# A change to a kernel

A Trainium2 kernel in Tile. Each change is traced through the code before it is run; then its result is given, and at the end why.

## The inputs

From the reference program:

~~~python
D_MODEL = 1024
BATCH = 1
SEQ = 1024
DEPTH = 2
N_MIXERS = 2
RWKV_HEAD = 64
RWKV_HEADS = D_MODEL // RWKV_HEAD
DECAY_LORA = 64
AAA_LORA = 64
MV_LORA = 32
GATE_LORA = 160
GN_EPS = 64e-5
N_RWKV_BRANCHES = 6
ATT_HEADS = 16
QK_HEAD = 64
V_HEAD = 64
Q_LORA = 256
KV_LORA = 128
IDX_HEADS = 8
IDX_DIM = 64
TOPK_MAX = 256
Q_BLOCK = 128
DSA_IN = Q_LORA + KV_LORA + IDX_DIM + IDX_HEADS
REL_BUCKETS = 32
REL_MAX_DIST = 128
D_FF = 2816
CONV_W = 3
DN_ALPHA = (2 * DEPTH) ** 0.25
DN_BETA = (8 * DEPTH) ** -0.25
LN_EPS = 1e-5
kernel_name = "hybrid_rwkv7_dsa_convffn_deepnorm"
~~~

The reference program's inputs, by name, type and shape:

~~~text
x: float32 [1, 1024, 1024]
ln_g: float32 [2, 2, 1024]
ln_b: float32 [2, 2, 1024]
rwkv_mix: float32 [1, 6, 1024]
rwkv_w_rkv: float32 [1, 3, 1024, 1024]
rwkv_w0: float32 [1, 1024]
rwkv_w1: float32 [1, 1024, 64]
rwkv_w2: float32 [1, 64, 1024]
rwkv_a0: float32 [1, 1024]
rwkv_a1: float32 [1, 1024, 64]
rwkv_a2: float32 [1, 64, 1024]
rwkv_v0: float32 [0, 1024]
rwkv_v1: float32 [0, 1024, 32]
rwkv_v2: float32 [0, 32, 1024]
rwkv_g1: float32 [1, 1024, 160]
rwkv_g2: float32 [1, 160, 1024]
rwkv_k_k: float32 [1, 1024]
rwkv_k_a: float32 [1, 1024]
rwkv_r_k: float32 [1, 16, 64]
rwkv_lnx_g: float32 [1, 1024]
rwkv_lnx_b: float32 [1, 1024]
rwkv_w_o: float32 [1, 1024, 1024]
dsa_w_in: float32 [1, 1024, 456]
dsa_q_norm_g: float32 [1, 256]
dsa_kv_norm_g: float32 [1, 128]
dsa_w_uq: float32 [1, 256, 1024]
dsa_w_uk: float32 [1, 16, 64, 128]
dsa_w_uv: float32 [1, 16, 128, 64]
dsa_w_qidx: float32 [1, 256, 512]
dsa_kidx_g: float32 [1, 64]
dsa_kidx_b: float32 [1, 64]
dsa_w_o: float32 [1, 1024, 1024]
rel_bias: float32 [32, 16]
ffn_w_up: float32 [2, 1024, 5632]
ffn_conv_w: float32 [2, 3, 5632]
ffn_conv_b: float32 [2, 5632]
ffn_w_down: float32 [2, 2816, 1024]
~~~

## The kernel

This version passes the check below. Parts that the changes do not touch are left out, as marked.

~~~python
import math
from contextlib import ExitStack, nullcontext
import concourse.bass as bass
import concourse.tile as tile
from concourse import mybir
F32 = mybir.dt.float32
F32R = mybir.dt.float32r
BF16 = mybir.dt.bfloat16
AF = mybir.ActivationFunctionType
ALU = mybir.AluOpType
AX = mybir.AxisListType
D = 1024
T = 1024
KT = 8
E05 = math.exp(-0.5)
ALPHA = 4.0 ** 0.25
LN_EPS = 1e-5
GN_EPS = 64e-5
F_FF = 2816
NF = F_FF // 128
V_MIX, V_W0, V_A0, V_KK, V_KA, V_RK = 0, 48, 56, 64, 72, 80
V_CW, V_CB = 88, 88 + 2 * 3 * 44
V_END = V_CB + 2 * 44
B_LG, B_LB, B_LN = 0, 1, 2
class Ctx:
    pass
class Rows:
    def __init__(self, pool, name):
        self.tiles = [pool.tile([128, D], F32, name=f"{name}_{i}") for i in range(8)]
    def __getitem__(self, idx):
        r, c = idx if isinstance(idx, tuple) else (idx, slice(None))
        return self.tiles[r.start // 128][:, c]
def f32(ap):
    return ap.bitcast(F32)
def split(k, raw, hi, lo, hi_eng="a", lo_eng="p"):
    nc = k.nc
    if hi_eng == "a":
        nc.scalar.copy(hi, raw)
    elif hi_eng == "v":
        nc.vector.tensor_copy(hi, raw)
    else:
        nc.gpsimd.tensor_scalar(hi, raw, 1.0, 0.0, ALU.mult, ALU.add)
    eng = nc.vector if lo_eng == "v" else nc.gpsimd
    eng.tensor_tensor(lo, raw, f32(hi), ALU.subtract)
def mm3(k, ps, lhs, rhs, start, stop, **kw):
    mm = k.nc.tensor.matmul
    mm(ps, lhs[0], rhs[0], start=start, stop=False, **kw)
    mm(ps, lhs[0], rhs[1], start=False, stop=False, **kw)
    mm(ps, lhs[1], rhs[0], start=False, stop=stop, **kw)
def rstd_of(k, pool, var, n, eps, scale=1.0, tag="rs"):
    nc = k.nc
    ve = pool.tile([128, n], F32, name="ve", tag=tag + "v", bufs=2)
    nc.vector.tensor_scalar(ve, var, scale, eps, ALU.mult, ALU.add)
    rs = pool.tile([128, n], F32, name="rs", tag=tag + "r", bufs=2)
    nc.gpsimd.tensor_tensor(rs, ve, k.mhalf[:, :n], ALU.pow)
    return rs
def layer_norm_rows(k, pool, res, g, b, out, eng="pp", sums=None, junk=None):
    nc = k.nc
    def tiny(name, n=1):
        return pool.tile([128, n], F32, name=name, tag=name, bufs=2)
    ve, rs, nm = tiny("lnve"), tiny("lnrs"), tiny("lnnm")
    if sums is None:
        st, mv = tiny("lnst", 12), tiny("lnmv", 2)
# ... lines 64 to 84 left out
def load_rows(k, pool, idx, tag, bufs):
    t = pool.tile([128, D], F32, name=f"row{idx}", tag=tag, bufs=bufs)
    k.nc.sync.dma_start(t, k.bvec[idx : idx + 1, :].to_broadcast([128, D]))
    return t
def wsplit(k, u, ap, n=512, lo_eng="v", raw=None):
    raw = (raw or u)("wr")[:, :n]
    lo, hi = u("wl", F32R)[:, :n], u("wh", F32R)[:, :n]
    k.nc.sync.dma_start(raw, ap)
    split(k, raw, hi, lo, "a", lo_eng)
    return hi, lo
def out_z(k, acc, Z, z, g):
    zt = [z(tt, g) for tt in range(4)]
    for i in range(4):
        pt = acc("zt")
        for tt in range(4):
            k.nc.tensor.transpose(pt[:, tt * 128 : (tt + 1) * 128], zt[tt][:, i * 128 : (i + 1) * 128], k.ident)
        split(k, pt, Z[:, 0, i], Z[:, 1, i], "a", "v")
    return Z
def residual(k, r, src, row, ch, ps):
    k.nc.sync.dma_start(r, src[row : row + 128, ch * 512 : (ch + 1) * 512])
    k.nc.vector.scalar_tensor_tensor(r, r, ALPHA, ps, ALU.mult, ALU.add)
def norm_store(k, pool, r, lnw, dst, row, eng="pp", **kw):
    layer_norm_rows(k, pool, r, *lnw, r, eng, **kw)
    for ch in range(2):
        k.nc.sync.dma_start(dst[row : row + 128, ch * 512 : (ch + 1) * 512], r[ch])
# ... lines 110 to 130 left out
    def w_of(kt, ch, u, lo_eng):
        return wsplit(k, u, w_ap[kt * 128 : (kt + 1) * 128, ch * 512 : (ch + 1) * 512], lo_eng=lo_eng, raw=raw)
    def part(tt, ch, kt, w):
        Zk = Z[kt // 4][:, :, kt % 4, tt * 128 : tt * 128 + 128]
        mm3(k, a[tt, ch], (Zk[:, 0], Zk[:, 1]), w, kt == 0, kt == KT - 1)
# ... lines 136 to 163 left out
def run(gen, n=1 << 30):
    for _ in range(n):
        if next(gen, gen) is gen:
            return
def interleave(main, n, *sides):
    done = [0] * len(sides)
    for i, _ in enumerate(main):
        for j, (side, m) in enumerate(sides):
            want = min(m, -(-m * (i + 1) // n))
            run(side, want - done[j])
            done[j] = want
    for side, m in sides:
        run(side)
def chain(*gens):
    for g in gens:
        yield from g
def once(f, *args):
    f(*args)
    yield
class Pools:
    def __init__(self, tc):
        self.tc, self.open = tc, {}
    def add(self, name, **kw):
        cm = self.tc.tile_pool(name=name, bufs=1, reuse_waits="tile", **kw)
        pool = cm.__enter__()
        self.open[id(pool)] = cm
        return pool
    def psum(self, name, **kw):
        return self.add(name, space=bass.MemoryType.PSUM, **kw)
    def close(self, *pools):
        for p in pools:
            self.open.pop(id(p)).__exit__(None, None, None)
CFG = {'order': 'k0 r0 a0 A0 v0 x1 l0 l1 x0 d0 b0 i0 w0 W0 r1 d1', 'da': 'p', 'db': 'p', 'kk': 'p', 'uv': 'a', 'go': 'v', 'gz': 'p', 'wr': 'pppv', 'wk': 'vp', 'wv': 'pv', 'xl': 'ppp', 'xp': 'vppppppp', 'p1': 'q0 w q5 i4 t1 at i5', 'n1': 27, 'n2a': 26, 'n2b': 19, 'n3': 20, 'n4': 12, 'qp': 2, 'lag': 2, 'cm': 'pppp', 'phc': 'aaaa', 'olc': 'a', 'qm': 'av', 'quq': 'p', 'quk': 'v', 'sh': 16, 'tc': 'a', 'kve': 'a', 'cB': 'a', 'cU': 'a', 'cY': 'a', 'cV': 'aaaa', 'cR': 'aaaa', 'cT': 'a', 'cM': 'a', 'cUV': 'v', 'sq': 'a', 'kkE': 'a', 'pfl': 'n', 'l2': 'v', 'l1': 'v', 'wo0': 'vppvppvp', 'wl': 'ppvv', 'wl2': 'v', 'wl3': 'vv', 'gz2': 'v', 'yq': 'a', 'pfo': 0, 'pf0': 0, 'pf1': 1, 'pf2': 2, 'dwo0': 'pppppppp', 'dwl': 'vvvv', 'dwl2': 'v', 'dwl3': 'vv', 'tke': 'av', 'rt': 'f2 l0 z f0 f1 p0 p2 l1 f3 p1 p3 p4 l2 l4 l5 l3', 'dt': 'l0 a z l1 p0 p4 p2 p3 p1 l5 l2 l3 l4', 'eT1': 'pvpvvvpv', 'eT3': 'pvpvpppv', 'fs0': 'x0 x1 y1 y0 x2 y2 x3 y3 r0 r1 u0 r3 u3 r2 u4 u6 u2 u7 u5 u1', 'fs1': 'x0 y0 x1 x3 y1 x2 y2 r0 u0 y3 r1 r2 u1 r3 u3 u4 u2 u5 u6 u7', 'eT2': 'vvvvvvvv', 'e22': 'vvvvvvvv', 'eR': 'vvvvvvvv', 'tkp': 'vv', 'kvs': 1, 'ln0': 'pp', 'ln1': 'vv', 'ln2': 'pppppppv', 'ln3': 'pppppppv', 'ln4': ['pp', 'pp'], 'gl': 2, 'ga': '0g1g', 'dl0': 'pppppvppp'}
CP = lambda k, n: k.nc.vector.tensor_copy if n == "v" else k.nc.scalar.copy
def rwkv(k, src, dst):
    nc, tc = k.nc, k.tc
    E = lambda n: nc.vector if CFG[n] == "v" else nc.gpsimd
    pools = Pools(tc)
    P_, M_ = pools.add("rw", side="left"), pools.add("rwm", side="left")
    PS = pools.psum("rwps")
    DR = k.dram
    zs = Rows(DR, "zs")
    gsc = DR.tile([2, 160, 512], F32, name="gsc")
    def u(name, dt=F32):
        return P_.tile([128, 512], dt, name=name, tag="u", bufs=k.NU)
    def t(name, dt=F32):
        return M_.tile([128, 512], dt, name=name, tag="t", bufs=5)
    def w4(name, shape):
        return P_.tile(shape, F32, name=name, tag="w", bufs=1)
    def acc(name):
        return PS.tile([128, 512], F32, name=name, tag="acc", bufs=4)
    def mi(name):
        return PS.tile([128, 512], F32, name=name, tag="mi", bufs=1)
    def ud(name):
        return PS.tile([128, 512], F32, name=name, tag="ud", bufs=1)
    def stp(name):
        return PS.tile([128, 512], F32, name=name, tag="st", bufs=2)
    maskA = M_.tile([128, 128], F32, name="maskA")
    nc.sync.dma_start(maskA, k.c_maskA)
    selB = M_.tile([40, 4, 128], F32R, name="selB")
# ... lines 224 to 226 left out
    bsel = M_.tile([128, 2], F32, name="bsel")
    nc.sync.dma_start(bsel, k.c_bsel)
    smask = M_.tile([128, 512], F32, name="smask")
    nc.vector.memset(smask, 1.0)
    nc.vector.memset(smask.rearrange("p (c i) -> p c i", i=64)[:, :, 0:1], 0.0)
    omka = M_.tile([128, 8], F32, name="omka")
    nc.vector.tensor_scalar(omka, k.vec[:, V_KA : V_KA + 8], -1.0, 1.0, ALU.mult, ALU.add)
    omm = M_.tile([128, 48], F32, name="omm")
    nc.vector.tensor_scalar(omm, k.vec[:, V_MIX : V_MIX + 48], -1.0, 1.0, ALU.mult, ALU.add)
    SB = [M_.tile([128, 4, 2, 64], F32, name=f"S{g}") for g in range(2)]
    for z in SB:
        nc.gpsimd.memset(z, 0.0)
    halo = M_.tile([128, 8], F32, name="halo")
    nc.gpsimd.memset(halo, 0.0)
    st = {}
    un = {}
    def load_x(hf):
        xT = P_.tile([128, 8, 513], F32, name="xT", tag="xT", bufs=1)
# ... lines 245 to 261 left out
        st[hf] = dict(xT=xT)
    def mixed(hf, kt, n, xx=None, eng="p"):
        xT = st[hf]["xT"]
        xm, lo, hi = t("xm"), u("xml", F32R), u("xmh", F32R)
        c = V_MIX + 8 * n + kt
        mix = k.vec[:, c : c + 1]
        if xx is not None:
            nc.vector.scalar_tensor_tensor(xm, xx, mix, xT[:, kt, 1:513], ALU.mult, ALU.add)
        else:
            nc.scalar.activation(xm, xT[:, kt, 1:513], AF.Copy, scale=omm[:, c - V_MIX : c - V_MIX + 1])
            nc.vector.scalar_tensor_tensor(xm, xT[:, kt, 0:512], mix, xm, ALU.mult, ALU.add)
        split(k, xm, hi, lo, "a", eng)
        return hi, lo
    def wtile(ap, n=512, lo_eng="v"):
        return wsplit(k, u, ap, n, lo_eng, raw)
    def raw(name):
        return P_.tile([128, 512], F32, name=name, tag="raw", bufs=3)
    def lora1(hf):
# ... lines 280 to 290 left out
        hw = M_.tile([128, 512], F32R, name="hw", tag="hw", bufs=1)
# ... lines 292 to 295 left out
        ha = M_.tile([128, 512], F32R, name="ha", tag="ha", bufs=1)
# ... lines 297 to 305 left out
        st[hf].update(hw=hw, ha=ha)
    ahead = {}
    PF = [CFG['pf0'], CFG['pf1'], CFG['pf2']]
    def operands(hf, n, g, kt):
        w = wtile(
            k.w_rkv[n, kt * 128 : (kt + 1) * 128, g * 512 : (g + 1) * 512],
            lo_eng=(p_ := CFG[("wr", "wk", "wv")[n]])[kt % len(p_)],
        )
        return w, mixed(hf, kt, n, None, CFG["xp"][kt])
    def prefetch(hf, n, g, m):
        for kt in range(m):
            ahead[hf, n, g, kt] = operands(hf, n, g, kt)
    def proj(hf, n, g, token_major):
        a = [acc("pa") for _ in range(4)]
        for kt in range(KT):
            w, xm = ahead.pop((hf, n, g, kt), None) or operands(hf, n, g, kt)
            f, e = kt == 0, kt == KT - 1
            for m in range(4):
                sl = slice(m * 128, (m + 1) * 128)
                if token_major:
                    mm3(k, a[m], (xm[0][:, sl], xm[1][:, sl]), w, f, e)
                else:
                    mm3(k, a[m], (w[0][:, sl], w[1][:, sl]), xm, f, e)
        return a
    def vproj(hf, g):
        a = proj(hf, 2, g, True)
        if g == 0 and CFG["pfl"] == "n":
            prefetch(hf, 0, 1, PF[0])
        v = un[hf, g]["v"] = []
        for tt in range(4):
            v.append(M_.tile([128, 512], F32, name="v", tag="v", bufs=4))
            CP(k, CFG["cV"][tt])(v[tt], a[tt])
    def slot(ap, x):
        return ap.rearrange("p (c x i) -> p c x i", x=2, i=64)[:, :, x, :]
    def v2(ap):
        return ap.rearrange("p (c i) -> p c i", i=64)
    def lora2(hf, g):
        h_ = st[hf]
        AR = P_.tile([128, 4, 1024], F32, name="AR", tag="AR", bufs=2)
# ... lines 345 to 360 left out
    def decays(hf, g):
        s = un[hf, g]
        AR, sg = s["AR"], s["sg"]
        BK = P_.tile([128, 4, 1024], F32, name="BK", tag="BK", bufs=1)
        PC = M_.tile([128, 4, 8], F32, name="PC", tag="PC", bufs=2)
# ... lines 366 to 383 left out
    def head_sums(ps, src_, i):
        for tt in range(4):
            nc.tensor.matmul(
                ps[:, tt, 2 * i : 2 * i + 2], src_[:, tt * 128 : (tt + 1) * 128], bsel, start=True, stop=True
            )
    def kproj(hf, g):
        s = un[hf, g]
        AR, BK = s["AR"], s["BK"]
# ... lines 392 to 412 left out
        rn = M_.tile([128, 4, 8], F32, name="rn", tag="rn", bufs=1)
# ... lines 414 to 418 left out
        rnb = M_.tile([40, 512], F32R, name="rnb", tag="rnb", bufs=1)
# ... lines 420 to 426 left out
    def bonus(hf, g):
        s = un[hf, g]
        AR, BK = s["AR"], s["BK"]
        bon = M_.tile([128, 4, 8], F32, name="bon", tag="bon", bufs=2)
# ... lines 431 to 442 left out
    def rproj(hf, g):
        AR = un[hf, g]["AR"]
        a = proj(hf, 0, g, False)
        prefetch(hf, 1, g, PF[1])
        for i in range(4):
            CP(k, CFG["cR"][i])(slot(AR[:, i], 1), v2(a[i]))
    def prep(hf, g, half):
        s = un[hf, g]
        AR, BK = s["AR"], s["BK"]
        if half == 0:
            s["MA"], s["B"] = [], []
        for c in range(4 * half, 4 * half + 4):
            cs = slice(128 * c, 128 * c + 128)
            if c % 4 == 0:
                MA = M_.tile([128, 4, 8, 128], F32, name="MA", tag="MA", bufs=2)
# ... lines 458 to 468 left out
            B = M_.tile([128, 4, 128], F32, name="B", tag="B", bufs=8)
# ... lines 470 to 474 left out
    def invert(hf, g):
        s = un[hf, g]
        Ln = [m.rearrange("p c a i -> p (c a) i") for m in s["MA"]]
        Lt = P_.tile([128, 32, 32], F32, name="Lt", tag="Lt", bufs=1)
# ... lines 479 to 484 left out
        tmp = M_.tile([128, 256], F32, name="ltmp")
# ... lines 486 to 496 left out
        for sub in range(2):
            L = Ln[sub]
            TX = w4("TX", [128, 32, 32])
# ... lines 500 to 518 left out
    def uv_fill(hf, g, c):
        s = un[hf, g]
        if c == 0:
            s["UV"] = []
            s["lgb"] = [M_.tile([128, 512], F32, name=n, tag=n, bufs=1) for n in ("lg", "lb")]
# ... lines 524 to 528 left out
        UV = M_.tile([128, 8, 64], F32, name="UV", tag="UV", bufs=2)
# ... lines 530 to 537 left out
    def wkv(hf, g, c):
        s = un[hf, g]
        MA, B, AR = s["MA"][c // 4][:, c % 4], s["B"][c], s["AR"]
        q, tt = c % 2, c // 2
        if q == 0:
            s["y"] = M_.tile([128, 512], F32, name="y", tag="y", bufs=2)
        S = SB[g]
        UV = s["UV"].pop(0) if c else uv_fill(hf, g, 0)
# ... lines 546 to 556 left out
        U0 = M_.tile([128, 8, 64], F32, name="U0", tag="U0", bufs=1)
        CP(k, CFG["cU"])(U0[64:], sp[:64])
        ups = PS.tile([128, 8, 64], F32, name="ups", tag="ud", bufs=1)
# ... lines 560 to 562 left out
        dps = PS.tile([128, 4, 64], F32, name="dps", tag="ud", bufs=1)
# ... lines 564 to 567 left out
        for h in range(2):
            hs = slice(64 * h, 64 * h + 64)
            nc.vector.tensor_tensor(S[hs, :, h], S[hs, :, h], dps[hs], ALU.add)
            last = nc.vector.tensor_tensor(
                S[hs, :, h], S[hs, :, h], s["PC"][hs, :, c : c + 1].to_broadcast([64, 4, 64]), ALU.mult
            )
        for i in range(8):
            r0 = 64 if i == 0 else 0
            nc.tensor.matmul(
                sp[64:, i], MA[r0:, i, 64:], UV[r0:, i], start=False, stop=True, skip_group_check=True
            )
# ... lines 579 to 585 left out
    def gnorm(hf, g, tt):
# ... lines 587 to 589 left out
        mu = M_.tile([128, 8], F32, name="mu", tag="gnm", bufs=3)
        nc.vector.tensor_reduce(mu, y3, AX.X, ALU.add)
        nc.vector.tensor_scalar(mu, mu, -1.0 / 64, None, ALU.mult)
        nc.vector.tensor_tensor(y3, y3, mu[:, :, None].to_broadcast([128, 8, 64]), ALU.add)
        sq = M_.tile([128, 512], F32, name="ysq", tag="tg", bufs=1)
        if CFG["yq"] == "a":
# ... lines 596 to 598 left out
        vs = M_.tile([128, 8], F32, name="vs", tag="gvs", bufs=3)
        nc.vector.tensor_reduce(vs, sq.rearrange("p (a v) -> p a v", v=64), AX.X, ALU.add)
        s["gn"] = y, rstd_of(k, M_, vs, 8, GN_EPS, 1.0 / 64, tag="gn")
    def gnorm_out(hf, g, tt, after):
        s = un[hf, g]
        y, rs = s["gn"]
        y3 = y.rearrange("p (a v) -> p a v", v=64)
        z = s["v"][tt]
        with tc.issue_after(after.ins) if after is not None else nullcontext():
            nc.vector.tensor_tensor(y3, y3, rs[:, :, None].to_broadcast([128, 8, 64]), ALU.mult)
            E("go").tensor_tensor(y, y, s["lgb"][0], ALU.mult)
            E("gz").tensor_tensor(z, z, y, ALU.add)
        row = (hf * 4 + tt) * 128
        nc.sync.dma_start(zs[row : row + 128, 512 * g : 512 * g + 512], z)
    def post(hf):
# ... lines 614 to 624 left out
        def z(tt, g, acc=acc):
# ... lines 626 to 638 left out
            mm3(k, gp, (gh[:, tsl], gl[:, tsl]), (g2h, g2l), True, False)
            nc.tensor.matmul(gp, gs[:, tsl], g2s, start=False, stop=True)
            nc.vector.tensor_tensor(zt, zt, gp, ALU.mult)
            return zt
        def prep_z(g, tag, bufs, acc=acc):
            Z = P_.tile([128, 2, 4, 512], F32R, name="Z", tag=tag, bufs=bufs)
            return out_z(k, acc, Z, lambda tt, g: z(tt, g, acc), g)
        lnw = lambda: [load_rows(k, P_, B_LN + i, t_, 1) for i, t_ in enumerate(("w", "Lt"))]
        def res():
            if hf and k.rows:
                r = k.rows()
                return [r[:, :512], r[:, 512:]]
            return [u("res"), u("res")]
        def finish(Z):
# ... lines 653 to 656 left out
            def wlate(name, dt=F32):
                if not spare:
                    room = P_.tile([128, 8, 512], F32R, name="wl", tag="AR", bufs=2)
                    spare.extend(room[:, i] for i in range(8))
                return spare.pop(0)
            return out_proj_last(
                k, P_, u, raw, acc, lambda name: first.pop(0)(name), wlate, 8, res, Z, k.w_wo, src, dst, hf, lnw
            )
        return prep_z, finish
# ... lines 666 to 709 left out
STRASSEN = {"11": "11", "12": "21", "S2": "T2", "S1": "T1", "S3": "T3", "S4": "22", "22": "T4"}
def ffn(k, layer, src, dst):
# ... lines 712 to 714 left out
    P_ = pools.add(f"ffp{layer}", side=near)
    L_ = N_ = None
    bufs = {"P": (3, 12), "L": (4, 0), "N": (0, 6)} if layer == 0 else {"P": (2, 12), "L": (5, 0), "N": (0, 7)}
    hd = [k.dram.tile([2, 128, T], F32, name=f"hd{layer}_{i}") for i in range(NF // 2)]
    def t4(name, dt=F32, pool=None, shape=(128, 1024)):
        pool = pool or P_
        return pool.tile(list(shape), dt, name=name, tag="t", bufs=bufs["P" if pool is P_ else "N"][1])
    def big(name, pool, shape=(128, 2, 4, 512), dt=F32R):
        return pool.tile(list(shape), dt, name=name, tag="big", bufs=bufs["P" if pool is P_ else "L"][0])
    def sm(name):
        return N_.tile([128, 2, 512], F32, name=name, tag="sm", bufs=3)
    def sub(o, a, b, eng=None):
        (eng or nc.vector).tensor_tensor(o, a, b, ALU.subtract)
    X, raws = {}, {}
    def eng(n):
        return nc.vector if n == "v" else nc.gpsimd
    def x_T(tt, ps):
        pool = P_ if tt < 4 else L_
        xr = xrs.pop(tt, None)
        if xr is None:
            xr = t4(f"xr{tt}")
# ... lines 736 to 741 left out
        for g in range(2):
            pt = ps()
            for i in range(4):
                kt = 4 * g + i
                nc.tensor.transpose(pt[:, i * 128 : (i + 1) * 128], xr[:, kt * 128 : (kt + 1) * 128], k.ident)
            pv.append(pt.rearrange("p (a b) -> p a b", a=4))
        def put(n, v, lo_eng):
            split(k, v, X[n][:, 0, :, sl], X[n][:, 1, :, sl], "a", lo_eng)
        if tt < 4:
            raws[tt] = t4("raw", shape=(128, 2, 4, 128))
            for g, n in enumerate(("11", "21")):
                put(n, pv[g], "v")
                nc.gpsimd.tensor_tensor(
                    raws[tt][:, g], f32(X[n][:, 0, :, sl]), f32(X[n][:, 1, :, sl]), ALU.add
                )
# ... lines 757 to 768 left out
    def x_rest(tt):
        sl = slice(128 * tt, 128 * tt + 128)
        for i, n in enumerate(("T3", "T4")):
            split(k, raws[tt][:, i], X[n][:, 0, :, sl], X[n][:, 1, :, sl], "a", CFG["eT3"][4 * layer + tt])
    W = {}
    def w_load(f, pool=None):
        W[f] = {}
        for j, c in enumerate((f, NF + f)):
            wr = t4("wr", pool=pool)
            nc.sync.dma_start(
                wr.rearrange("p (a b) -> p a b", a=8),
                k.w_up[layer].rearrange("(a p) c -> p a c", p=128)[:, :, c * 128 : (c + 1) * 128],
            )
            for i in range(2):
                W[f][f"{j + 1}{i + 1}"] = wr[:, 512 * i : 512 * i + 512]
# ... lines 784 to 799 left out
    def w_mm(ps, f, n, x, start, stop):
        o = W[f].pop("o" + n)
        for kt in range(4):
            cs = slice(128 * kt, 128 * kt + 128)
            mm3(
                k, ps, (o[:, 0, cs], o[:, 1, cs]), (X[x][:, 0, kt], X[x][:, 1, kt]), start and kt == 0,
                stop and kt == 3, skip_group_check=True,
            )
    P = {}
    def bank(name, pool=None):
        return (pool or PX).tile([128, 512], F32, name=name, tag="b", bufs=4)
# ... lines 811 to 844 left out
    def gated(f):
        u = P.pop(f)["u"]
        gate, val = conv(u[0], f), conv(u[1], NF + f)
        nc.scalar.activation(gate, gate, AF.Silu)
        nc.vector.tensor_tensor(val, val, gate, ALU.mult)
        nc.sync.dma_start(hd[f // 2][f % 2], val)
# ... lines 851 to 854 left out
        def row():
            r = xrs[4 + len(xrs)] = t4("xr")
            return r
# ... lines 858 to 861 left out
    for tt in range(4):
        if psum:
            run(x_T(tt, lambda: psum("pt")))
        yield
    k.rows = None
    L_, N_ = pools.add(f"ffl{layer}", side=far), pools.add(f"ffn{layer}", side=far)
    PX, PY = pools.psum(f"ffpx{layer}", side="left"), pools.psum(f"ffpy{layer}", side="right")
    if not psum:
        for tt in range(4):
            run(x_T(tt, lambda: bank("pt")))
        for n in ("11", "12"):
            w_op(0, n)
# ... lines 874 to 879 left out
    def x_part(o):
        if o == "r":
            return x_rest(rest.pop(0))
        if o == "y":
            return run(half.pop(0))
        half.append(x_T(more.pop(0), lambda: bank("pt", two[0])))
        run(half[-1], 1)
        two.reverse()
# ... lines 888 to 892 left out
    AHEAD = 4
# ... lines 894 to 916 left out
    NPAIR = NF // 2
# ... lines 918 to 921 left out
    acc = []
    R = {}
    def d_load(p):
        r = R[p] = dict(raw=big("raw", P_ if p in in_P else L_, (128, 8, 512), F32))
        raw = r["raw"]
        nc.sync.dma_start(raw[:, 0:4].rearrange("p (f a) c -> p f (a c)", f=2), hd[p].rearrange("f p c -> p f c"))
        nc.sync.dma_start(
            raw[:, 4:8].rearrange("p (f a) c -> p f (a c)", f=2),
            k.w_down[layer, p * 256 : (p + 1) * 256, :].rearrange("(f p) c -> p f c", p=128),
        )
# ... lines 932 to 950 left out
        at = {"11": slice(0, 5, 4), "12": slice(2, 7, 4), "S3": slice(1, 6, 4), "S4": slice(2, 8, 5), "22": slice(3, 7, 3)}
        split(k, raw[:, at[n]] if n in at else r["q"], hi, lo, "a", lo_eng)
    def add_to(hf, tt, ch, ps, first):
        o = acc[hf][:, tt, 512 * ch : 512 * ch + 512]
        nc.vector.scalar_tensor_tensor(o, o, ALPHA if first else 1.0, ps, ALU.mult, ALU.add)
    B_ = {}
# ... lines 957 to 981 left out
    def d_ops(j):
        if j < len(dsteps) and j not in done:
            done.add(j)
            gi, n = dsteps[j]
            for i, p in enumerate(groups[gi]):
                d_op(p, n, N_ if i == 2 else P_, CFG["dl0"][3 * j + i] if j < 3 else "v" if i == 2 and n in ("11", "12", "S4") else "p")
    hs = []
    def tail_op(f):
        if layer == 1 and f == NF - 1:
            room = [t4("to", F32R, N_) for _ in range(4)]
        else:
            room = big("to", L_, (128, 4, 1024))
            room = [room[:, i] for i in range(4)]
        for i, ap in enumerate((hd[f // 2][f % 2], k.w_down[layer, f * 128 : (f + 1) * 128, :])):
            raw = t4("tr")
            nc.sync.dma_start(raw, ap)
            split(k, raw, room[2 * i], room[2 * i + 1], "a", "p")
        hs.append(room)
    late = [NF - CFG["gl"] + i for i in range(CFG["gl"])]
    for j, (gi, n) in enumerate(dsteps):
        for x in CFG["ga"] if j == 0 else "":
            if x == "g":
                gated(late.pop(0))
            else:
                d_ops(int(x))
# ... lines 1007 to 1011 left out
        if j == 0:
            while late:
                gated(late.pop(0))
        if gi == ng - 1 and n in ("S2", "S3", "S4") and (i := ("S2", "S3", "S4").index(n)) < len(tail):
            tail_op(tail[i])
# ... lines 1017 to 1021 left out
    for z in range(2):
        if layer == 0:
            lnw.append(L_.tile([128, D], F32, name=f"lnw{z}"))
        else:
            lnw.append(sm("lnw").rearrange("p a b -> p (a b)"))
        i = B_LN + 4 * layer + 2 + z
        nc.sync.dma_start(lnw[z], k.bvec[i : i + 1, :].to_broadcast([128, D]))
    if layer == 0:
        pools.close(P_, N_, PY)
        yield
    for tt in range(8):
        tsl = slice(128 * tt, 128 * tt + 128)
        r = [acc[tt // 4][:, tt % 4, 512 * ch : 512 * ch + 512] for ch in range(2)]
        sums = L_.tile([128, 2], F32, name="lns", tag="lns", bufs=2)
# ... lines 1036 to 1043 left out
        kw = {} if layer else dict(sums=sums, junk=L_.tile([128, 512], BF16, name="lnj", tag="lnj", bufs=1))
# ... lines 1045 to 1048 left out
def dsa(k, src, dst):
    nc, tc = k.nc, k.tc
    TOPK = 256
    NEG = -1e30
    pools = Pools(tc)
    P_, T_, PL = pools.add("dsp", side="right"), pools.add("dst", side="right"), pools.psum("dspl", side="right")
    zs = Rows(k.dram, "zd")
    def u(name, dt=F32):
        return P_.tile([128, 512], dt, name=name, tag="u", bufs=6)
    def tagged(pool, tag, bufs, cols=512):
        return lambda name, dt=F32: pool().tile([128, cols], dt, name=name, tag=tag, bufs=bufs)
    p_, m_ = lambda: P_, lambda: M_
    qr, ph_, qw = tagged(p_, "qr", 2), tagged(p_, "ph", 3), tagged(m_, "qw", 4)
    cm_, ol_ = tagged(m_, "cm", 3, 256), tagged(m_, "ols", 1)
    def w4(name, shape=(128, 1024), dt=F32):
        return P_.tile(list(shape), dt, name=name, tag="tmp", bufs=8)
    def ps_tile(tag, name):
        bufs = {"l": 4, "tp": 2, "o": 1, "ol": 1}[tag]
        return (PL if tag == "l" else PS).tile([128, 512], F32, name=name, tag=tag, bufs=bufs)
    def acc(name):
        return ps_tile("l", name)
    def big(name, shape):
        return P_.tile(list(shape), F32R, name=name, tag="big", bufs=3)
    def small(name, n, dt=F32, bufs=4, pool=None):
        return (pool or M_).tile([128, n], dt, name=name, tag=name, bufs=bufs)
    rows = {}
    def x_load(tt):
        rows[tt] = []
        for g in range(2):
            xr = u("xr")
            nc.sync.dma_start(xr, src[tt * 128 : tt * 128 + 128, 512 * g : 512 * g + 512])
            rows[tt].append(xr)
    wqk = k.dram.tile([8, 2, 128, 512], F32, name="wqk")
    uq = T_.tile([128, 8, 256], F32, name="uq", tag="toep", bufs=1)
    nc.sync.dma_start(uq, k.w_uq.rearrange("p (h c) -> p h c", h=8))
    for h4 in range(2):
        uk = u("uk")
        nc.sync.dma_start(uk, k.w_uk[:, 512 * h4 : 512 * h4 + 512])
        for g in range(2):
            gs = slice(64 * g, 64 * g + 64)
            for kt in range(2):
                ps = acc("wqk")
                for h in range(4):
                    hc = slice(128 * h, 128 * h + 128)
                    nc.tensor.matmul(
                        ps[:, hc], uq[gs, 4 * h4 + h, 128 * kt : 128 * kt + 128], uk[gs, hc], start=True, stop=True
                    )
# ... lines 1096 to 1102 left out
    for kt in range(KT):
        wt = w4("win", (128, 2, 512), F32R)
        raw = qr("wr")
        nc.sync.dma_start(raw[:, :456], k.w_in[kt * 128 : (kt + 1) * 128, :])
        split(k, raw[:, :456], wt[:, 0, :456], wt[:, 1, :456], "a", "pv"[kt % 2])
        win.append(wt)
    grow = ph_("grow")
    nc.sync.dma_start(grow, k.dsa_rows[0:1, :].to_broadcast([128, 512]))
    kv = P_.tile([128, 8, 128], F32, name="kv")
    widx = P_.tile([128, 8, 8], F32, name="widx")
    yield
    xt, hts = {}, {}
    def x_T(tt):
        if tt % 2 == 0:
            xt[tt // 2] = big("X", (128, 2, 8, 256))
        X = xt[tt // 2]
        for g in range(2):
            pt = acc("pt")
            for i in range(4):
                nc.tensor.transpose(
                    pt[:, i * 128 : (i + 1) * 128], rows[tt][g][:, i * 128 : (i + 1) * 128], k.ident
                )
            pv = pt.rearrange("p (a b) -> p a b", a=4)
# ... lines 1126 to 1128 left out
    def w_in(t8):
        X = xt[t8 // 2]
# ... lines 1131 to 1137 left out
        va = small("va", 3, pool=P_)
        junk = qr("junk")
        nc.scalar.activation(junk[:, :256], ps[:, :256], AF.Square, scale=1.0 / 16, accum_out=va[:, 0:1])
        nc.scalar.activation(
            junk[:, 256:384], ps[:, 256:384], AF.Square, scale=128.0 ** -0.5, accum_out=va[:, 1:2]
        )
        st = small("st", 6, pool=P_)
        nc.vector.bn_stats(st, ps[:, 384:448])
        mv = small("mv", 2, pool=P_)
        nc.vector.bn_aggr(mv, st)
        nc.vector.tensor_scalar(va[:, 0:2], va[:, 0:2], 1e-6, None, ALU.add)
        nc.vector.tensor_scalar(va[:, 2:3], mv[:, 1:2], LN_EPS, None, ALU.add)
        rs = small("rs3", 3, pool=P_)
        nc.gpsimd.tensor_tensor(rs, va, k.mhalf[:, :3], ALU.pow)
        if t8 == 0:
            hts[8] = T_.tile([128, 4, 512], F32, name="hn", tag="wq", bufs=1)
        hn = hts[t8] = hts[8][:, t8] if t8 < 4 else u("hn")
        nc.vector.scalar_tensor_tensor(hn[:, :256], ps[:, :256], rs[:, 0:1], grow[:, :256], ALU.mult, ALU.mult)
        nc.vector.scalar_tensor_tensor(
            hn[:, 256:384], ps[:, 256:384], rs[:, 1:2], grow[:, 256:384], ALU.mult, ALU.mult
        )
        nc.vector.tensor_scalar(hn[:, 384:448], ps[:, 384:448], mv[:, 0:1], rs[:, 2:3], ALU.subtract, ALU.mult)
        nc.vector.tensor_scalar(widx[:, t8, :], ps[:, 448:456], 8.0 ** -0.5 * 0.125, None, ALU.mult)
        nc.vector.tensor_tensor(hn[:, 384:448], hn[:, 384:448], grow[:, 384:448], ALU.mult)
        nc.vector.tensor_tensor(hn[:, 384:448], hn[:, 384:448], grow[:, 448:512], ALU.add)
        nc.vector.tensor_copy(hn[:, 448:512], hn[:, 384:448])
        if CFG["kve"] == "a":
            return nc.scalar.copy(kv[:, t8], hn[:, 256:384])
        return (nc.vector if CFG["kve"] == "v" else nc.gpsimd).tensor_scalar(kv[:, t8], hn[:, 256:384], 1.0, 0.0, ALU.mult, ALU.add)
    def h_T(t8):
        pt = acc("ht")
        for i in range(4):
            nc.tensor.transpose(pt[:, i * 128 : (i + 1) * 128], hts[t8][:, i * 128 : (i + 1) * 128], k.ident)
        pv = pt.rearrange("p (a b) -> p a b", a=4)
        ksl = slice(128 * t8, 128 * t8 + 128)
        nc.scalar.copy(XTh[:, :, ksl], pv)
        nc.vector.tensor_tensor(XTl[:, :, ksl], pv, f32(XTh[:, :, ksl]), ALU.subtract)
    done = [None]
    LAG = CFG['lag']
# ... lines 1177 to 1182 left out
    def early(n):
        for _ in range(n):
            f, tt = pend.pop(0)
            r = f(tt)
            if f is w_in:
                done[0] = r
# ... lines 1189 to 1193 left out
    M_, PS = pools.add("dsm", side="left"), pools.psum("dsps", side="left")
    XTh = M_.tile([128, 4, 1024], F32R, name="XTh")
    XTl = M_.tile([128, 4, 1024], F32R, name="XTl")
# ... lines 1197 to 1199 left out
    def w_in_rest():
        early(1)
        yield
        for tt in (4, 5):
            h_T(tt)
        early(1)
        yield
        for tt in (6, 7):
            h_T(tt)
        yield
    wq_ = T_.tile([128, 4, 512], F32R, name="wq", tag="wq", bufs=1)
    wq = []
    for kt in range(2):
        raw = qr("wr")
        nc.sync.dma_start(raw, k.w_qidx[kt * 128 : (kt + 1) * 128, :])
        wq.append((wq_[:, 2 * kt], wq_[:, 2 * kt + 1]))
        split(k, raw, *wq[kt], "a", "p")
    c31 = M_.tile([128, 16], F32, name="c31")
    nc.sync.dma_start(c31, k.c31[0:1, :].to_broadcast([128, 16]))
    toep = []
    def load_toep(g, after):
        t_ = T_.tile([128, 8, 256], F32, name="toep", tag="wq" if g else "toep", bufs=1)
        toep.append(t_)
        nc.sync.dma_start(t_, k.toep[:, 8 * g : 8 * g + 8])
        for h in range(0, 8, 2):
            with tc.issue_after(after.ins):
                nc.gpsimd.tensor_tensor(
                    t_[:, h : h + 2], t_[:, h : h + 2],
                    c31[:, 8 * g + h : 8 * g + h + 2, None].to_broadcast([128, 2, 256]), ALU.subtract,
                )
    load_toep(0, done[0])
    wuv = M_.tile([128, 16, 64], F32, name="wuv")
    nc.sync.dma_start(wuv, k.w_uv)
    cmask = M_.tile([128, 256], F32, name="cmask")
    nc.gpsimd.memset(cmask, 0.0)
    nc.gpsimd.affine_select(
        cmask[:, 128:], cmask[:, 128:], pattern=[[-1, 128]], compare_op=ALU.is_ge, fill=NEG, base=0,
        channel_multiplier=1,
    )
    QS = {}
    def qidx(lo, n):
        QS[lo] = big("QS", (128, 8, n))
        for m in range(4):
            cs = slice(128 * m, 128 * m + 128)
            ps = acc("qi")
            for kt in range(2):
                mm3(
                    k, ps[:, :n], (wq[kt][0][:, cs], wq[kt][1][:, cs]),
                    (XTh[:, kt, lo : lo + n], XTl[:, kt, lo : lo + n]), kt == 0, kt == 1,
                )
            for j in range(2):
                q_, pj = QS[lo][:, 2 * m + j], ps[64 * j : 64 * j + 64, :n]
                nc.scalar.copy(q_[:64], pj)
                if j:
                    nc.scalar.copy(q_[64:], pj)
                    nc.vector.tensor_tensor(q_[64:], pj, f32(q_[64:]), ALU.subtract)
                else:
                    nc.vector.tensor_tensor(q_[64:], pj, f32(q_[:64]), ALU.subtract)
    sc = {}
    def indexer(b):
        W = 128 * (b + 1)
        s = M_.tile([128, W], F32, name=f"sc{b}")
        sc[b] = s
        lo = 256 if b < 4 else 512
        qs = slice(128 * b - lo, 128 * b - lo + 128)
        for n0 in range(0, W, 512):
            n1 = min(W, n0 + 512)
            n = n1 - n0
            for h in range(8):
                ps = acc("si")
                q_ = QS[lo][:, h, qs]
                nc.tensor.matmul(ps[:, :n], q_, XTh[:, 3, n0:n1], start=True, stop=False)
                nc.tensor.matmul(ps[:, :n], q_, XTl[:, 3, n0:n1], start=False, stop=True)
                r = u("relu")
                nc.scalar.activation(r[:, :n], ps[:, :n], AF.Relu)
                if h == 0:
                    nc.vector.tensor_scalar(s[:, n0:n1], r[:, :n], widx[:, b, 0:1], 0.0, ALU.mult, ALU.add)
                else:
                    nc.vector.scalar_tensor_tensor(
                        s[:, n0:n1], r[:, :n], widx[:, b, h : h + 1], s[:, n0:n1], ALU.mult, ALU.add
                    )
                yield
        nc.gpsimd.affine_select(
            s[:, W - 128 :], s[:, W - 128 :], pattern=[[-1, 128]], compare_op=ALU.is_ge, fill=-3e38, base=0,
            channel_multiplier=1,
        )
    I16, U16, I32 = mybir.dt.int16, mybir.dt.uint16, mybir.dt.int32
    def topk(blocks):
        tag = f"_{blocks[0]}"
        st = []
        def cj():
            return M_.tile([128, 1024], I16, name="cj", tag="cj", bufs=2)
        def tiny(s, name, dt=F32):
            return M_.tile([128, 1], dt, name=f"{name}{s['i']}{tag}")
        def half(s, dt, i):
            return sc[s["b"]].bitcast(dt).rearrange("p (a b) -> p a b", b=2)[:, :, i]
        def search(s, keys, first, lim):
            W, act, cnt, v = s["W"], s["act"], s["cnt"], s["v"]
            c = s["c"]
            nc.vector.memset(c, 0.5 - first if act else float(first))
            for bit in range(15, -1, -1):
                if act:
                    with tc.high_priority():
                        nc.scalar.activation(cj()[:, :W], keys, AF.Sign, bias=c, accum_out=cnt)
                else:
                    nc.vector.tensor_scalar(cj()[:, :W], keys, c, None, ALU.is_ge, ALU.add, accum_out=cnt)
                e = nc.vector if CFG["tkp"][s["i"]] == "v" else nc.gpsimd
                e.tensor_scalar(v, cnt, lim, 0.5, ALU.is_lt, ALU.subtract)
                e.tensor_scalar(c, v, float(1 << bit) * (1 if act else -1), c, ALU.mult, ALU.add)
                yield
            nc.vector.tensor_scalar(c, c, -1.0 if act else 1.0, 0.0 if act else -0.5, ALU.mult, ALU.add)
        def block(s):
            W, act = s["W"], s["act"]
            h = s["h"] = M_.tile([128, 1024], I16, name="top", tag=f"top{s['i']}", bufs=1)[:, :W]
            lk = M_.tile([128, 1024], U16, name="low", tag=f"low{s['i']}", bufs=1)[:, :W]
# ... lines 1315 to 1342 left out
            nc.vector.tensor_scalar(need, need, -1.0, float(TOPK), ALU.mult, ALU.add)
            eq, cum = w4("eq")[:, :W], w4("cum")[:, :W]
            nc.vector.tensor_scalar(eq, key, pf, None, ALU.is_equal)
            nc.vector.tensor_tensor_scan(cum, eq, eq, 0.0, ALU.add, ALU.max)
# ... lines 1347 to 1353 left out
        for _ in range(33):
# ... lines 1355 to 1358 left out
    def qabs(pr, g):
        Q = big("Q", (128, 2, 8, 256))
# ... lines 1361 to 1386 left out
    live = {}
    def logits(b, g, g4):
        W = 128 * (b + 1)
        near = min(W, 256)
        far = W - near
        Q = qa[b // 2, g]
# ... lines 1393 to 1397 left out
        for h4 in range(4):
            h = 4 * (2 * g + g4) + h4
            p = w4("p")
            mn = small("mn", 4, bufs=8)
            cm = cm_("cm")
            mk = sc[b][:, far:] if b >= 2 else cmask[:, 256 - near :]
            (nc.vector if CFG["cm"][h4] == "v" else nc.gpsimd).tensor_tensor(cm[:, :near], mk, toep[g][:, h % 8, 256 - near :], ALU.add)
            segs = []
            for n0 in range(0, W, 512):
                n1 = min(W, n0 + 512)
                ps = acc("lg")
                mm3(
                    k, ps[:, : n1 - n0], (Q[:, 0, h % 8, qs], Q[:, 1, h % 8, qs]), (XTh[:, 2, n0:n1], XTl[:, 2, n0:n1]),
                    True, True,
                )
                if n0 < far:
                    e = min(n1, far)
                    segs.append((n0, e, ps[:, : e - n0], sc[b][:, n0:e]))
                if n1 > far:
                    a = max(n0, far)
                    segs.append((a, n1, ps[:, a - n0 : n1 - n0], cm[:, a - far : n1 - far]))
            for i, (a, e, pv, mv_) in enumerate(segs):
                nc.vector.tensor_tensor_reduce(
# ... lines 1421 to 1429 left out
    def kv_split():
        for i in range(2):
            hi = M_.tile([128, 512], F32R, name="kvh", tag=f"top{i}", bufs=1)
            lo = M_.tile([128, 512], F32R, name="kvl", tag=f"low{i}", bufs=1)
            split(k, kv[:, 4 * i : 4 * i + 4].rearrange("p a b -> p (a b)"), hi, lo, "a", "p")
            kvs.append((hi, lo))
    def values(b, g, g4):
# ... lines 1437 to 1442 left out
        for kt in range(b + 2):
            if kt <= b:
                tp = ps_tile("tp", "tp")
                for h4 in range(4):
                    nc.tensor.transpose(
                        tp[:, 128 * h4 : 128 * h4 + 128], pt[h4][:, 128 * kt : 128 * kt + 128], k.ident
                    )
                if kvs:
                    ph[kt] = ph_("ph", F32R), M_.tile([128, 512], F32R, name="pl", tag="cj", bufs=2)
# ... lines 1452 to 1458 left out
            elif kt:
                nc.tensor.matmul(ol, kv[:, kt - 1], ph[kt - 1], start=kt == 1, stop=kt == b + 1)
        ols = ol_("ols")
        (nc.vector.tensor_copy if CFG["olc"] == "v" else nc.scalar.copy)(ols, ol)
        for h4 in range(4):
            c0 = 64 * (4 * g4 + h4)
            nc.tensor.matmul(
                ops[:, c0 : c0 + 64], ols[:, 128 * h4 : 128 * h4 + 128], wuv[:, 4 * (2 * g + g4) + h4, :], start=True,
                stop=True,
            )
        if g4 == 1:
# ... lines 1470 to 1472 left out
            nc.vector.tensor_tensor(
                zt.rearrange("p (a v) -> p a v", v=64), ops.rearrange("p (a v) -> p a v", v=64),
                ri[:, :, None].to_broadcast([128, 8, 64]), ALU.mult,
            )
            if (b, g) == (7, 1):
# ... lines 1478 to 1480 left out
    def z_of(hf, g, ps):
        def z(tt, g):
            if (4 * hf + tt, g) == (7, 1):
                return live["z"]
            zt = u("zt")
            row = (hf * 4 + tt) * 128
            nc.sync.dma_start(zt, zs[row : row + 128, 512 * g : 512 * g + 512])
            return zt
        return out_z(k, ps, big("Z", (128, 2, 4, 512)), z, g)
    def res():
        r = k.rows() if k.rows else w4("res")
        return [r[:, :512], r[:, 512:]]
    def lnw():
        return [load_rows(k, P_, B_LN + 4 + i, "tmp", 8) for i in range(2)]
    units = [(2 * pr + bb, g, g4) for pr in range(4) for g in range(2) for bb in range(2) for g4 in range(2)]
    def attention(u0, u1, n1):
        for n in range(u0, u1):
            if n == 0:
                logits(*units[0])
            if n % 4 == CFG["qp"] and n // 4 < 7:
                qabs((n // 4 + 1) // 2, (n // 4 + 1) % 2)
                yield
            if n + 1 < n1:
                logits(*units[n + 1])
                yield
            values(*units[n])
            yield
    win_rest = w_in_rest()
    def mix(main, *sides):
        done = [0] * len(sides)
        for i, _ in enumerate(main):
            for j, (side, m, n) in enumerate(sides):
                want = min(m, -(-m * (i + 1) // n))
                run(side, want - done[j])
                done[j] = want
        for side, m, n in sides:
            run(side)
# ... lines 1518 to 1521 left out
    run(indexer(3))
    parts = dict(w=lambda: win_rest, q0=lambda: once(qabs, 0, 0), q5=lambda: once(qidx, 512, 512), t1=lambda: once(load_toep, 1, done[0]),
                 i4=lambda: once(run, indexer(4)), i5=lambda: once(run, indexer(5)), at=lambda: attention(0, 7, 8))
    mix(chain(*[parts[x]() for x in CFG["p1"].split()]), (topk([2, 3]), 33, CFG["n1"]))
    mix(
        chain(attention(7, 8, 9), attention(8, 15, 16)),
# ... lines 1528 to 1535 left out
    Z = [z_of(0, g, acc) for g in range(2)]
# ... lines 1537 to 1541 left out
    def wlate(name, dt=F32):
        if name == "wr":
            return u(name)
        if not spare:
            room = [big("wl", (128, 8, 512))] + [
                T_.tile([128, 4, 512], F32R, name="wl", tag=t_, bufs=1) for t_ in ("toep", "wq")
            ]
            for t_ in room + [w4("wl", (128, 2, 512), F32R) for _ in range(4)]:
                spare.extend(t_[:, i] for i in range(t_.shape[1]))
        return spare.pop(0)
    Z = [z_of(1, 0, acc)]
    post1 = out_proj_last(
        k, T_, u, None, acc, lambda name: ps_tile(next(last), name), wlate, 12, res, Z, k.w_wo2, src, dst, 1, lnw
    )
    tp = k.psum = lambda name: ps_tile("tp", name)
    for o in CFG["dt"].split():
        if o == "a":
# ... lines 1559 to 1568 left out
_INS = ["x", "w_rkv", "w_l1", "w_w2", "w_a2", "w_g2", "w_g2s", "w_wo", "w_up", "w_down", "w_in", "w_qidx", "w_uq", "w_uk", "w_uv", "w_wo2", "toep", "c31",
        "dsa_rows", "vecs", "bvec", "c_ident", "c_maskA",
        "c_selB", "c_bsel"]
_BUCKET_STARTS = [0, 1, 2, 3, 4, 5, 6, 7, 8, 9, 10, 11, 12, 13, 14, 15, 16, 19, 21, 24, 27, 31, 35, 40, 46, 52, 59, 67,
                  77, 87, 99, 113]
def host_layout(i):
    import numpy as np
    A = lambda n: np.asarray(i[n])
# ... lines 1577 to 1601 left out
    )[None, :]
    fm = lambda v: np.asarray(v).reshape(-1, 128).T
    cols = [fm(A("rwkv_mix")[0])]
    cols += [fm(A("rwkv_" + n)[0]) for n in ("w0", "a0", "k_k", "k_a", "r_k")]
# ... lines 1606 to 1616 left out
    o["c_maskA"] = np.tile(np.concatenate([lt, le], 1), (2, 1))
# ... lines 1618 to 1626 left out
def setup(tc, args, es):
# ... lines 1628 to 1633 left out
    k.dram = es.enter_context(tc.tile_pool(name="scratch", bufs=1, space=bass.MemoryType.DRAM))
    C = es.enter_context(tc.tile_pool(name="consts", bufs=1, reuse_waits="tile"))
    k.ident = C.tile([128, 128], F32, name="ident")
    k.nc.sync.dma_start(k.ident, k.c_ident)
    k.vec = C.tile([128, V_END], F32, name="vec")
    k.nc.sync.dma_start(k.vec, k.vecs)
    k.mhalf = C.tile([128, 16], F32, name="mhalf")
    k.nc.gpsimd.memset(k.mhalf, -0.5)
    return k
def trunk(tc, *args):
    with ExitStack() as es:
        k = setup(tc, args[:-1], es)
        out = args[-1]
        x1, x2, x3 = (Rows(k.dram, f"x{i}") for i in (1, 2, 3))
        drive([rwkv(k, k.x, x1), ffn(k, 0, x1, x2), dsa(k, x2, x3), ffn(k, 1, x3, out)])
def drive(phases):
    for i, ph in enumerate(phases):
        next(ph)
        if i:
            for _ in phases[i - 1]:
                next(ph)
            if i < len(phases) - 1:
                next(ph)
    run(phases[-1])
def kernel(**inputs):
# ... lines 1659 to 1666 left out
    for name in _INS:
        a = _np.ascontiguousarray(host[name])
        arrays[f"in_{name}_dram"] = a
        args.append(nc.dram_tensor(f"in_{name}_dram", a.shape, _mybir.dt.from_np(a.dtype), kind="ExternalInput").ap())
    args.append(nc.dram_tensor("out_0_dram", (T, D), F32, kind="ExternalOutput").ap())
# ... lines 1672 to 1676 left out
~~~

## The check

Each version is built for the chip and then run in the instruction-level simulator with its race detector on. The run must end, and the outputs must be finite and agree with the reference within bounds. A version can fail by a data race, a semaphore race, a deadlock, NaN or inf, wrong values, a read of memory that it has not written, or a refusal by the build. The simulator fills memory that was never written with NaN and refuses most reads of bytes that still belong to an earlier tile. Tile gives a tile its slot at its first write; tiles of one tag take their slots in the order in which the code first writes them, while other ready work may be reordered; a deadlock over slots is found when the kernel is built. The race detector takes semaphore waits and drains, with what follows from them, as order. Queue order serves between TensorE's matmuls and transposes, except in the row-tile case below; on another engine it does not order a compute instruction's write after an earlier compute instruction's read, whatever the distance. It also counts as data races, when nothing orders them, two engines on one PSUM bank and 32-partition quadrant, reads included; two matmuls from different row tiles of one tiling mode into one bank and quadrant; and two Pool instructions in which different Q7 cores both read or both write the same 16 partitions, the cores being counted from each operand's start partition. A wait on an engine's compute instruction covers its earlier compute instructions. Most reads of SBUF or PSUM bytes last written under another tensor's name are refused, padding included.

## Change 1, to the kernel above

~~~diff
--- before.py
+++ after.py
@@ -1262,23 +1262,31 @@
         sc[b] = s
         lo = 256 if b < 4 else 512
         qs = slice(128 * b - lo, 128 * b - lo + 128)
+        dg = [qr("dg").rearrange("p (a b) -> p a b", a=4) for _ in range(2)]
+        for i in range(2):
+            nc.gpsimd.tensor_tensor(
+                dg[i], k.ident[:, None, :].to_broadcast([128, 4, 128]),
+                widx[:, b, 4 * i : 4 * i + 4, None].to_broadcast([128, 4, 128]), ALU.mult,
+            )
         for n0 in range(0, W, 512):
             n1 = min(W, n0 + 512)
             n = n1 - n0
+            tot, rs = acc("st"), {}
+            def weigh(h):
+                nc.tensor.matmul(tot[:, :n], dg[h // 4][:, h % 4], rs.pop(h)[:, :n], start=h == 0, stop=h == 7)
             for h in range(8):
                 ps = acc("si")
                 q_ = QS[lo][:, h, qs]
                 nc.tensor.matmul(ps[:, :n], q_, XTh[:, 3, n0:n1], start=True, stop=False)
                 nc.tensor.matmul(ps[:, :n], q_, XTl[:, 3, n0:n1], start=False, stop=True)
-                r = u("relu")
+                r = rs[h] = u("relu")
                 nc.scalar.activation(r[:, :n], ps[:, :n], AF.Relu)
-                if h == 0:
-                    nc.vector.tensor_scalar(s[:, n0:n1], r[:, :n], widx[:, b, 0:1], 0.0, ALU.mult, ALU.add)
-                else:
-                    nc.vector.scalar_tensor_tensor(
-                        s[:, n0:n1], r[:, :n], widx[:, b, h : h + 1], s[:, n0:n1], ALU.mult, ALU.add
-                    )
+                if h >= 2:
+                    weigh(h - 2)
                 yield
+            weigh(6)
+            weigh(7)
+            nc.vector.tensor_copy(s[:, n0:n1], tot[:, :n])
         nc.gpsimd.affine_select(
             s[:, W - 128 :], s[:, W - 128 :], pattern=[[-1, 128]], compare_op=ALU.is_ge, fill=-3e38, base=0,
             channel_multiplier=1,
~~~

### Trace

1. The diff in order.
 - Hunk a: `dg = [qr("dg")...]` takes two tiles of tag `qr` (`tagged(p_, "qr", 2)`, [128, 512] F32), viewed as [128, 4, 128]. Two Pool multiplies fill them from `k.ident` and `widx`.
 - Hunk b: `tot` is a further tile of PSUM tag `l` (4 bufs), one per 512-column chunk. `rs` is a dict.
 - Hunk c: `weigh(h)` is an fp32 matmul into `tot`, `start` at h == 0 and `stop` at h == 7.
 - Hunk d: the relu tile (tag `u`, 6 bufs) is kept in `rs[h]`. The vector accumulation into `s` goes.
 - Hunk e: `weigh(h - 2)` from h = 2, then `weigh(6)`, `weigh(7)` and a vector copy of `tot` to `s`.

2. Does the arithmetic hold? `dg[i][p, a, m] = ident[p, m] * widx[p, b, 4i + a]`, a diagonal matrix per head. The matmul gives lhsT.T @ rhs, so row m of the product is `widx[m, h] * r[m, :]`. Heads 0-3 come from dg[0] and 4-7 from dg[1] through `h // 4` and `h % 4`. Eight products accumulate: the old weighted sum, in fp32 in PSUM. Off-diagonal terms are 0 times a finite relu, so no NaN arises. Only rounding differs.

3. Are the operands legal? The Pool inputs and outputs are all in SBUF, and `None` with `to_broadcast` already appears on `c31`. `k.ident` is loaded in `setup`, and `widx[:, b]` is written by `w_in` for that block. The fp32 lhsT is [128, 128], the rhs is at most [128, 512], and the output is at most one 2 KiB bank. F32 by F32 matmuls already exist in the `wqk` build. The closing read is one PSUM input on VectorE. Legal.

4. Can the accumulation group be spoiled? Between weigh(0) and weigh(7), TensorE starts other groups with `start=True`. The Trainium skill's PSUM page says such a start clears the bits of its own bank on the written quadrants. `[128, 512]` F32 fills a bank, so `tot` sits alone. In trip h = 0 there is no weigh; h = 2 issues weigh(0) with start; h = 7 issues weigh(5); then 6 and 7, the last with stop. All eight heads are added, none twice, and `rs.pop(h)` finds each key. Python closures over `tot`, `rs` and `n` are rebound per chunk, after the previous chunk's weigh(7). Sound.

5. Does `tot` starve tag `l`? First writes run ps0, ps1, ps2, tot, ps3, and so on. Each `ps` is freed by its relu, which needs nothing of `tot`. With slots taken from a free pool, `tot` holds one and three circulate. Logits between the yields use at most two `ps` per head, W being at most 1024, freed by their own reductions. No cycle here alone.

6. Does tag `u` suffice? At h = 2, r0, r1 and r2 are written before weigh(0), so three slots are needed of six. At `run(indexer(3))` some `hn` tiles of t8 >= 4 may still await `h_T` in `w_in_rest`. `w_in_rest` calls `early(1)` twice, so two pending items remain when it starts; with lag 2 these are plausibly w_in(6) and w_in(7), which leaves hn4 and hn5 live at that point and four slots free. The lines that fill `pend` are left out, so this is a reading, but even three live tiles would leave three slots.

7. Races? The copy reads `tot` after weigh(7), a dependence Tile tracks. The relu read of `ps` and the write of `tot` are in different banks. The affine_select on `s` follows the copy through the same tile. The vector instructions removed took reads of `widx` and `r` with them; `r` is now released by weigh. All matmuls here use 128 rows, apart from nothing new. The two Pool multiplies write different tiles over the same partitions, each core on its own 16. None found.

8. How long are both `qr` slots held? `qr` has exactly two buffers and `dg` takes both. dg[0] is read by weigh(3) of the last chunk and dg[1] by weigh(7) of the last chunk. So no other `qr` tile can be written from the start of an indexer until nearly its end. Is another `qr` tile written, in code order, inside that span?
 - `run(indexer(3))`, `once(run, indexer(4))` and `once(run, indexer(5))` run without another code piece between their yields. A `junk` or `wr` before or after them only waits. No cycle.
 - Indexers 6 and 7 are not in the printed calls. `topk` of blocks 6 and 7 needs them before attention on those blocks, units 24-31. The phase `mix(chain(attention(7, 8, 9), attention(8, 15, 16)), ...` has its sides left out, but two paces, `n2a` 26 and `n2b` 19, exist in CFG. A topk side and an indexer side fit them.

9. What does that main contain? attention(7, 8, 9): two yields (logits of 8, values of 7). attention(8, 15, 16): n = 8 two, n = 9 two, n = 10 has 10 % 4 == 2, so `qabs(1, 1)` runs first at about the seventh step. n = 14 gives `qabs(2, 0)`. An indexer side of 16 + 16 yields over 19 or 26 steps stands inside indexer 6 at the seventh step (about yield 9 to 11 of 16), with `dg` live.

10. Does `qabs` write a `qr` tile? Its lines are left out. It has to use the DRAM `wqk` weights, stored as [128, 512] pieces, and the tags `qr` (two 512-wide raw tiles) and `qw` (four 512-wide tiles) are declared together; `qw` is used by no printed line. A load into `qr` followed by a split into `qw` is the probable form, though not certain.

11. If so: the raw load in `qabs` waits for dg[0] or dg[1], that is, for weigh(3) or weigh(7) of indexer 6's second chunk. Those need relus of later `si` tiles, tag `l`. First writes of tag `l` keep code order, and the `qabs` accumulators or the logits that use their Q come before those `si` tiles and wait for the raw load. Load waits on weigh, weigh on `si`, `si` on the earlier `l` tile, that tile on the load. The build would find a slot deadlock. The old indexer held no `qr` slot, so it had no such edge.

12. Weighing: arithmetic, operand legality, banks and ordering close. The riskiest access is the long hold of both `qr` slots across yields. It closes for indexers 3, 4 and 5. For 6 and 7 it depends on left-out lines which most likely interleave them with `qabs` loads. The forecast is a deadlock over slots at build; failing that, a pass.

Verdict before the run: it deadlocks (chance of passing: 36 in 100).

### Result

The version passed the check. It also gave the right result on a Trainium2 chip.

## Why change 1 passed

A near version deadlocked:

~~~text
DeadlockException: Deadlock detected!
Tile dg_14418 (needed by I-14419, InstTensorTensor from kernel.py::1267) is waiting for a slot of tag 'tmp' of pool 'dsp' (bufs=8); all of that tag's slots are held by win_13491, win_13496, win_13501, win_13506, win_13511, win_13516, win_13521, win_13526.
Tile cm_14960 (needed by I-14961, InstTensorTensor from kernel.py::1411) is waiting for a slot of tag 'cm' (without tag= or offset=, a tile's tag is its name) of pool 'dsm' (bufs=3); all of that tag's slots are held by cm_14930, cm_14940, cm_14950.
[cut]
~~~

From that version to this one:

~~~diff
--- before.py
+++ after.py
@@ -1257,5 +1257,4 @@
                     nc.vector.tensor_tensor(q_[64:], pj, f32(q_[:64]), ALU.subtract)
     sc = {}
-    dg_ = lambda name: w4(name).rearrange("p (a b) -> p a b", a=8)
     def indexer(b):
         W = 128 * (b + 1)
@@ -1264,8 +1263,10 @@
         lo = 256 if b < 4 else 512
         qs = slice(128 * b - lo, 128 * b - lo + 128)
-        dg = dg_("dg")
-        nc.gpsimd.tensor_tensor(
-            dg, k.ident[:, None, :].to_broadcast([128, 8, 128]), widx[:, b, :, None].to_broadcast([128, 8, 128]), ALU.mult
-        )
+        dg = [qr("dg").rearrange("p (a b) -> p a b", a=4) for _ in range(2)]
+        for i in range(2):
+            nc.gpsimd.tensor_tensor(
+                dg[i], k.ident[:, None, :].to_broadcast([128, 4, 128]),
+                widx[:, b, 4 * i : 4 * i + 4, None].to_broadcast([128, 4, 128]), ALU.mult,
+            )
         for n0 in range(0, W, 512):
             n1 = min(W, n0 + 512)
@@ -1273,5 +1274,5 @@
             tot, rs = acc("st"), {}
             def weigh(h):
-                nc.tensor.matmul(tot[:, :n], dg[:, h], rs.pop(h)[:, :n], start=h == 0, stop=h == 7)
+                nc.tensor.matmul(tot[:, :n], dg[h // 4][:, h % 4], rs.pop(h)[:, :n], start=h == 0, stop=h == 7)
             for h in range(8):
                 ps = acc("si")
~~~

The easiest place to break is where `dg` gets its slots while `w_in_rest` is still pending. The message does not name the block: `run(indexer(3))` is the first indexer call printed, and the call for block 2, which `topk([2, 3])` needs, is left out. The near version took `dg` from `w4`, tag `tmp`, 8 buffers. The message names all eight holders as `win` tiles. They are live because `w_in_rest` still has an `early(1)` call to come.

The last `w_in` therefore had to release `win`, while `dg` had to be written first. Likely the cycle closes through tags `u` and `l`: unweighed relu tiles keep their slots, `tot` gets its first write only from `weigh(0)`, which needs `dg`, and `w_in`'s later tiles wait behind them. The `cm` line is likely a consequence; the message is cut.

`dg = [qr("dg")...` moves the two halves to tag `qr`. Its printed earlier users, `junk`, which nothing printed reads, and the `wr` loads, which `split` reads right after, need nothing from the indexer. Indexers 3, 4 and 5 each run whole, so in code order `weigh(7)` of the last chunk comes before the next `qr` tile. The calls for blocks 2, 6 and 7 are not printed; for them only the pass speaks. `dg[h // 4][:, h % 4]` keeps the head indexing. `tot` has its own bank of tag `l`, so another group's start does not clear its bits, as the Trainium skill's PSUM page states. The slot rule comes from the check and the message.

The trace in hindsight. Step 11 carried the forecast: "The build would find a slot deadlock." It stacked three assumptions: that `qabs` writes a `qr` tile, that an indexer side is interleaved with that `qabs`, and that tag `l` order closes the cycle. None stands in a printed line, and step 12 turned them into "most likely". The printed calls show only whole runs: `run(indexer(3))`, `once(run, indexer(4))` and `once(run, indexer(5))`. On these, step 8 had already closed the hold of both slots, and that should have set the verdict. The pass shows that no such cycle exists; which of the three assumptions fails is not shown.

No step asked why `qr` rather than a larger tag was safe at the first `dg`; a pending `early(1)` call, seen in step 6 only for `hn`, keeps `win` live too. Step 7's "apart from nothing new" says nothing; its conclusion that the matmuls use 128 rows holds for `weigh`. Steps 2 to 4 recount correctly. Step 5's conclusion holds, but its "which needs nothing of `tot`" is true only directly: with six `u` slots, a later relu waits for a slot that a `weigh` into `tot` releases.

To carry over. When a change adds a tile to an existing tag, list who holds that tag's slots at the tile's first write and whether their last readers are traced earlier or later. Do not forecast a cycle whose every edge lies in unprinted lines.
